# A change to a kernel

A Trainium2 kernel in raw Bass. Each change is traced through the code before it is run; then its result is given, and at the end why.

## The inputs

From the reference program:

~~~python
D_MODEL = 2048
BATCH = 1
SEQ = 256
DEPTH = 1
N_ATTN_HEADS = 8
HEAD_DIM = 128
ATTN_WIDTH = N_ATTN_HEADS * HEAD_DIM
POOL_WIDTH = D_MODEL - ATTN_WIDTH
POOL_WINDOWS = (2, 4, 8, 16)
N_POOL_GROUPS = len(POOL_WINDOWS)
POOL_GROUP_DIM = POOL_WIDTH // N_POOL_GROUPS
MIX_WIDTH = ATTN_WIDTH + POOL_WIDTH
IN_PROJ_WIDTH = 3 * ATTN_WIDTH + POOL_WIDTH
MOBA_BLOCK = 256
MOBA_TOPK = 3
Q_CHUNK = 32
ROT_DIM = HEAD_DIM // 4
ROPE_THETA = 500000.0
D_FF = 5632
EPS = 1e-6
NEG_INF = -1e30
MAX_POS_OFFSET = 1024
kernel_name = "hymba_moba_pool_macaron_layer"
_drawn_inputs = setup_inputs
def setup_inputs(seed: int = 0) -> dict:
    key = jax.random.key(seed)
    ks = jax.random.split(key, 20)
    f32 = jnp.float32
    def normal(k, shape, fan_in):
        return jax.random.normal(k, shape, f32) * (fan_in ** -0.5)
    def gain(k, shape):
        return 1.0 + 0.02 * jax.random.normal(k, shape, f32)
    x = jax.random.normal(ks[0], (BATCH, SEQ, D_MODEL), f32)
    offsets = jax.random.randint(ks[1], (BATCH, 1), 0, MAX_POS_OFFSET, dtype=jnp.int32)
    positions = (jnp.arange(SEQ, dtype=jnp.int32)[None, :] + offsets).astype(jnp.int32)
    return {
        "x": x,
        "positions": positions,
        "norm_ffn1": gain(ks[2], (DEPTH, D_MODEL)),
        "w1_gate": normal(ks[3], (DEPTH, D_MODEL, D_FF), D_MODEL),
        "w1_up": normal(ks[4], (DEPTH, D_MODEL, D_FF), D_MODEL),
        "w1_down": normal(ks[5], (DEPTH, D_FF, D_MODEL), D_FF),
        "norm_mix": gain(ks[6], (DEPTH, D_MODEL)),
        "w_in": normal(ks[7], (DEPTH, D_MODEL, IN_PROJ_WIDTH), D_MODEL),
        "pool_w": normal(ks[8], (DEPTH, N_POOL_GROUPS, POOL_GROUP_DIM, POOL_GROUP_DIM), POOL_GROUP_DIM),
        "pool_scale": 1.0 + 0.1 * jax.random.normal(ks[9], (DEPTH, POOL_WIDTH), f32),
        "w_out": normal(ks[10], (DEPTH, MIX_WIDTH, D_MODEL), MIX_WIDTH),
        "norm_ffn2": gain(ks[11], (DEPTH, D_MODEL)),
        "w2_gate": normal(ks[12], (DEPTH, D_MODEL, D_FF), D_MODEL),
        "w2_up": normal(ks[13], (DEPTH, D_MODEL, D_FF), D_MODEL),
        "w2_down": normal(ks[14], (DEPTH, D_FF, D_MODEL), D_FF),
        "norm_final": gain(ks[15], (D_MODEL,)),
    }
def setup_inputs(seed=0):
    import zlib
    import numpy as np
    out = dict(_drawn_inputs(seed))
    spreads = {}
    factors = {'norm_ffn1': 6.471, 'norm_mix': 5.027, 'norm_ffn2': 8.0, 'norm_final': 2.747}
    for name, (base, spread) in spreads.items():
        noise = np.random.default_rng([zlib.crc32(name.encode()), seed]).standard_normal(out[name].shape)
        drawn = base * np.exp(spread * noise) if base else spread * noise
        out[name] = __import__('jax').numpy.asarray(drawn.astype(out[name].dtype))
    for name, factor in factors.items():
        out[name] = (out[name] * factor).astype(out[name].dtype)
    return out
~~~

## The kernel

This version passes the check below. Parts that the changes do not touch are left out, as marked.

~~~python
from contextlib import ExitStack
import numpy as np
import concourse.bass as bass
from concourse import mybir
F32 = mybir.dt.float32
F32R = mybir.dt.float32r
I32 = mybir.dt.int32
ALU = mybir.AluOpType
ACT = mybir.ActivationFunctionType
AX_X = mybir.AxisListType.X
P = 128
D = 2048
S = 256
FF = 5632
# ... lines 15 to 19 left out
ROT = HD // 4
# ... lines 21 to 24 left out
KT = D // P
FT = FF // P
SB = 4
QCOLS = SB * P
GATE_SBS = FF // QCOLS
PIECE_K = 2
# ... lines 31 to 34 left out
FIRST_ORDER = tuple((part, n) for n in range(TURNED_BY_PE) for part in (GATE, UP)) \
# ... lines 36 to 39 left out
RAW_SLOTS = 4
SPLIT_SLOTS = 4
TURN = 2 * RAW_SLOTS
PIECE = PIECE_K * QCOLS
ROW_BLOCKS = D // QCOLS
BLOCK_PIECES = FT // PIECE_K
ROW_PIECES = ROW_BLOCKS * BLOCK_PIECES
GATE_TURNS = 2 * GATE_SBS * SB_PIECES // TURN
FFN_TURNS = GATE_TURNS + ROW_PIECES // TURN
MID_TURNS = 12
MID_TURN = FFN_TURNS
MID_PIECES = MID_TURNS * TURN
FAST_SBS = GATE_SBS - 1
PAIRS = 3
ORDER = ("F0", "G8", "G10", "G12", "G14", "F1", "B0", "G6", "B1", "F3", "U6", "T1", "B21", "F2", "T2",
# ... lines 55 to 61 stand in the diff
            "T4": ("g0", 2), "T3": ("u0", 0), "B22": ("u0", 2),
            "U8": ("u2", 0), "U10": ("u2", 2), "U12": ("u3", 0), "U14": ("u3", 2)}
NARROW = ("F2", "B0", "B1")
SLOT_OF = {"g1": 0, "u2": 0, "u1": 1, "u3": 1, "g2": 2, "g0": 2, "g3": 3, "u0": 3}
SECOND = ("g0", "u0", "u2", "u3")
LOADS = (("g1", -6), ("g2", -2), ("u1", -1), ("g3", 0), ("g0", 3), ("u0", 5), ("u2", 10), ("u3", 14))
SUMS = ("t1_far", "t3_far", "t2_far", "t4_far", "t1", "t2", "t4")
SPLIT_BEFORE = {"t1_far": "F0", "t2_far": "F1", "t1": "B1", "t2": "T1", "t4": "B21"}
SUM_FOR = {"F1": "t3_far", "F3": "t4_far", "T1": "t1", "T2": "t2", "T4": "t4"}
S5, S7, S2, S12 = range(4)
P1_BANK, N5_BANK, N7_BANK, R6_BANK = 4, 5, 6, 7
# ... lines 73 to 76 left out
ROW_BANKS = (4, 6, 0, 2, 6, 0)
ROW_ORDER = tuple((b, kc) for kcs in ((0, 1, 2), (3,)) for b in (Q0, V0) for kc in kcs) \
    + tuple((b, kc) for b in (K0, Q1, K1, V1) for kc in range(4))
ROW_ENDS = (14, 16, 24, 32, 40, 48)
QK_BLOCKS, V_BLOCKS = (Q0, K0, Q1, K1), (V0, V1)
# ... lines 82 to 93 left out
MIX_AT, MIXED_AT = 67, 71
MIX_GROUPS, MIX_BANKS = (2, 3, 0, 1), (6, 0, 0, 2)
MIX_WEIGHTS_AT = (60, 61)
POOLED_AT = {67: (3, 2), 69: (1, 0)}
GATE_BANK, UP_BANK = 0, 2
# ... lines 99 to 109 stand in the diff
TAIL_PIECES = 4
STORED = ((0, S, 1, 0), (QCOLS, 2 * QCOLS, 0, 1), (S, QCOLS, 2, 0), (3 * QCOLS, D, 3, 0),
          (2 * QCOLS, 3 * QCOLS, 0, 2))
SCALED_BY_ACT = (slice(QCOLS, 2 * QCOLS), slice(2 * QCOLS, 3 * QCOLS))
SCALED_BY_DVE = (slice(0, S), slice(S, QCOLS), slice(3 * QCOLS, D))
LAST_HALVES = (slice(3 * QCOLS, 3 * QCOLS + S), slice(3 * QCOLS + S, D))
ROOT_D = float(np.sqrt(D))
EARLY_MEAN_AT = 10
# ... lines 118 to 123 left out
def layer_kernel(nc, x, positions, norm_ffn1, w1_gate, w1_up, w1_down, norm_mix, w_in, pool_w,
                 pool_scale, w_out, norm_ffn2, w2_gate, w2_up, w2_down, norm_final,
                 c_ident, c_mask, c_ratio, c_freq, out):
    with ExitStack() as ctx:
        place = [(nc.sbuf_base + 31) // 32 * 32]
        def at(name, shape, dt, offset=None):
            size = 4
            for n in shape[1:]:
                size *= n
            if offset is None:
                offset = place[0]
                place[0] += (size + 31) // 32 * 32
            return nc.alloc_sbuf_tensor_at(name, shape, dt, offset=offset)
        fast_at = place[0]
        xr = at("xr", [P, 2, D], F32)
        act_at = place[0]
# ... lines 140 to 142 left out
        raw = at("raw", [P, RAW_SLOTS, 2 * PIECE], F32)
        w_hi = at("w_hi", [P, SPLIT_SLOTS, PIECE], F32R)
        w_lo = at("w_lo", [P, SPLIT_SLOTS, PIECE], F32R)
        gu = at("gu", [P, 2, QCOLS], F32)
# ... lines 147 to 149 left out
        gains = at("gains", [P, 3 * KT + 8], F32)
        r_col = at("r_col", [P, 2], F32)
        col_tmp = at("col_tmp", [P, 2, 2], F32)
        block_sums = at("block_sums", [P, 2, ROW_BLOCKS + 1], F32)
        early_sum = at("early_sum", [P, 2], F32)
        whole_sum = at("whole_sum", [P, 2], F32)
        assert place[0] <= nc.sbuf_usable_end
        turned = at("turned", [P, 2 * SB, SB, SQ], F32, h_at + (FT - SB) * 2 * S * 4)
        squared = at("squared", [P, SB, 2 * SB, SQ], F32, h_at + (FT - 2) * 2 * S * 4)
        last_turned = at("last_turned", [P, 2 * SB, SB, SQ], F32, act_at)
# ... lines 160 to 165 stand in the diff
        out_rows = at("out_rows", [P, 2, D], F32, act_at)
        out_gain = at("out_gain", [P, D], F32, act_at + 2 * D * 4)
        end = place[0]
        place[0] = h_at + KT * 2 * S * 4
        qk = at("qk", [P, 2 * HEADS, S], F32)
        mix_hi = at("mix_hi", [P, GROUPS, 2, 2 * P], F32R, h_at + KT * 2 * S * 4)
        mix_lo = at("mix_lo", [P, GROUPS, 2, 2 * P], F32R, h_at + (KT + SB) * 2 * S * 4)
        pooled = at("pooled", [P, 2 * GROUPS, 2 * S], F32R, act_at + SB * 2 * S * 4)
# ... lines 174 to 199 left out
        banks = ctx.enter_context(nc.psum_tensor("banks", [P, 8, 512], F32))
        def sem(name):
            return ctx.enter_context(nc.semaphore(name))
        x_landed = [sem(f"x_landed{j}") for j in range(KT // 2)]
        raw_landed = [sem(f"raw_landed{j}") for j in range(RAW_SLOTS)]
# ... lines 205 to 207 left out
        half_landed = [sem(f"half_landed{j}") for j in range(RAW_SLOTS)]
# ... lines 209 to 212 left out
        hi_ready = sem("hi_ready")
        lo_ready = sem("lo_ready")
        piece_used = sem("piece_used")
# ... lines 216 to 220 left out
        act_hi_ready = sem("act_hi_ready")
        act_ready = sem("act_ready")
        silu_ready = sem("silu_ready")
        product_ready = sem("product_ready")
        h_squared = sem("h_squared")
# ... lines 226 to 228 left out
        x_restored = sem("x_restored")
        whole_act_ready = sem("whole_act_ready")
        form_step = sem("form_step")
        raw_forms_ready = sem("raw_forms_ready")
# ... lines 233 to 238 stand in the diff
        h_turned = sem("h_turned")
        h_hi_ready = sem("h_hi_ready")
        h_ready = sem("h_ready")
        block_added = sem("block_added")
# ... lines 243 to 294 left out
        ffns = [
            dict(gate=w1_gate, up=w1_up, down=w1_down, turn=0, first=0, sb=0, norm=0,
                 added=0, fast=0),
# ... lines 298 to 306 left out
        def raw_slot(chunk, shift):
            return (SLOT_OF[chunk] + shift) % RAW_SLOTS
        def width_of(name):
            return QCOLS if name in NARROW else PIECE
        def fast_raw(name, shift):
            if name == "F1":
                near = raw_slot("g1", shift)
                return raw[:, near:near + 2, 0:QCOLS]
            chunk, tile = CHUNK_OF[name]
            return raw[:, raw_slot(chunk, shift), tile * QCOLS:tile * QCOLS + width_of(name)]
        def fast_split(part, p, shift):
            slot = (p + shift) % SPLIT_SLOTS
# ... lines 319 to 324 stand in the diff
        @block.sync
        def _(sp):
            def load(dst, src, first, c, wait=True):
                if wait:
                    sp.wait_ge(lo_ready, first + 2 * c - 2 * RAW_SLOTS + 2)
                sp.dma_start(dst, src).then_inc(raw_landed[c % RAW_SLOTS], 16)
            def load_wide(w, kc, col, first, c, wait=True):
                load(raw[:, c % RAW_SLOTS, :].rearrange("p (t n) -> p t n", n=QCOLS),
                     w[kc * 4 * P:(kc + 1) * 4 * P, bass.ds(col, QCOLS)]
                     .rearrange("(t p) n -> p t n", p=P), first, c, wait)
# ... lines 335 to 339 left out
            def load_fast(f, i, shift):
                first = fast_first(f, i)
                for chunk, free in LOADS:
                    slot, kc = raw_slot(chunk, shift), int(chunk[1])
                    part = "gate" if chunk[0] == "g" else "up"
                    sp.wait_ge(lo_ready, first + free)
                    sp.dma_start(raw[:, slot, :].rearrange("p (t n) -> p t n", n=QCOLS),
                                 f[part][kc * 4 * P:(kc + 1) * 4 * P, QCOLS:]
                                 [:, bass.ds((i - 1) * QCOLS, QCOLS)]
                                 .rearrange("(t p) n -> p t n", p=P)).then_inc(raw_landed[slot], 16)
# ... lines 350 to 352 left out
            def load_start():
# ... lines 354 to 357 left out
                def half_chunk(p):
                    part, n = FIRST_ORDER[p]
                    if p >= TURN:
                        sp.wait_ge(lo_ready, p - TURN + 1)
                    sp.dma_start(raw[:, p // 2 % RAW_SLOTS, p % 2 * PIECE:(p % 2 + 1) * PIECE]
# ... lines 363 to 365 left out
                      .then_inc((half_landed, raw_landed)[p % 2][p // 2 % RAW_SLOTS], 16)
                sp.dma_start(ident[:, :], c_ident).then_inc(first_const_landed, 16)
                x_pair(0)
                sp.dma_start(raw[:, 0, 0:QCOLS], w1_gate[0:P, 0:QCOLS]).then_inc(first_tile_landed, 16)
# ... lines 370 to 378 left out
                for n, g in enumerate((norm_mix, norm_ffn2)):
                    sp.dma_start(gain_rows[n * KT:(n + 1) * KT, :],
                                 g.rearrange("l (k p) -> (l k) p", p=P)).then_inc(const_landed, 16)
                sp.dma_start(gain_rows[2 * KT:2 * KT + 8, :],
                             pool_scale.rearrange("l (k p) -> (l k) p", p=P))\
                  .then_inc(const_landed, 16)
                x_pair(5)
                for p in range(TURN, 2 * TURN):
# ... lines 387 to 395 stand in the diff
                        sp.wait_ge(lo_ready, first - 1)
                    if c in RESTORE_AT:
                        if c == RESTORE_AT[0]:
                            sp.wait_ge(product_ready, f["sb"] + GATE_SBS)
                        n = RESTORE_AT.index(c)
# ... lines 401 to 407 stand in the diff
                else:
                    load_gate_up_by_block(f)
                with sp.Fori(0, FAST_SBS // 2) as m:
                    load_fast(f, 2 * m + 1, 0)
                    load_fast(f, 2 * m + 2, 2)
                load_down(f)
                if f["turn"] == 0:
                    for c in range(4 * MID_TURNS):
                        sb, kc = c // 4, c % 4
                        if c < 24:
                            b, kc = ROW_ORDER[c]
# ... lines 419 to 423 left out
            for t in range(2):
                for a, b, by_dve, by_act in STORED:
                    if by_dve:
                        sp.wait_ge(row_scaled_dve, 3 * t + by_dve)
                    else:
                        sp.wait_ge(row_scaled_act, 2 * t + by_act)
                    sp.dma_start(out[t * P:(t + 1) * P, a:b],
                                 out_rows[:, t, a:b]).then_inc(out_stored, 16)
            sp.wait_ge(out_stored, 10 * 16)
        @block.tensor
        def _(pe):
            def multiply(first, p, bank, tiles, width, operand):
                s = p % SPLIT_SLOTS
                pe.wait_ge(lo_ready, first + p + 1)
                for b in range(width // P):
                    cols = [slice(j * width + b * P, j * width + (b + 1) * P)
# ... lines 440 to 443 left out
                    for j, k in enumerate(tiles):
                        mm = pe.matmul(banks[:, bank + b, 0:S], w_lo[:, s, cols[j]],
# ... lines 446 to 448 left out
            def rows_of(t, s, bank, operand, tiles, first, last):
                dst = banks[:, bank + t, :]
                hi, lo = slice(t * P, (t + 1) * P), slice(S + t * P, S + (t + 1) * P)
                for j, k in enumerate(tiles):
                    w = slice(j * QCOLS, (j + 1) * QCOLS)
                    pe.matmul(dst, operand[:, k, hi], w_hi[:, s, w], start=k == first, stop=False)
                    pe.matmul(dst, operand[:, k, lo], w_hi[:, s, w], start=False, stop=False)
                    mm = pe.matmul(dst, operand[:, k, hi], w_lo[:, s, w], start=False,
                                   stop=k == last)
                return mm
            def multiply_rows(begin, p, bank, operand, tiles, first, last):
                pe.wait_ge(lo_ready, begin + p + 1)
                for t in range(2):
                    mm = rows_of(t, p % SPLIT_SLOTS, bank, operand, tiles, first, last)
                mm.then_inc(piece_used, 1)
# ... lines 464 to 528 left out
            def add_product(bank, hi, lo, s, j, first, last):
                dst, w = banks[:, bank, :], slice(j * QCOLS, (j + 1) * QCOLS)
                pe.matmul(dst, hi, w_hi[:, s, w], start=first, stop=False)
                pe.matmul(dst, lo, w_hi[:, s, w], start=False, stop=False)
                return pe.matmul(dst, hi, w_lo[:, s, w], start=False, stop=last)
# ... lines 534 to 539 left out
            def form_products(slot, form, bank, last):
                for j in range(2):
                    mm = form_product(slot, j, form, j, bank, False, last and j == 1)
                return mm
            def fast_piece(name, slot):
# ... lines 545 to 558 left out
                if name in ("B21", "T4"):
                    t = 0 if name == "B21" else 1
                    for j in range(2):
                        mm = tile_product(slot, j, 2 + j, t, GATE_BANK + t, False, j == 1)
# ... lines 563 to 571 left out
                k, bank = int(name[1:]), GATE_BANK if name[0] == "G" else UP_BANK
                for t in range(2):
                    first = {"G8": t == 1, "U6": True}.get(name, False)
                    mm = rows_of(t, slot, bank, act, (k, k + 1), k if first else KT,
                                 k + 1 if name == "U14" else KT)
                return mm
            def fast_gate_up(f, i, shift):
                first, fi = fast_first(f, i), f["sb"] + i
                pe.wait_ge(silu_ready, fi)
                for p, name in enumerate(ORDER):
                    pe.wait_ge(lo_ready, first + p + 1)
                    if name == "F1":
                        pe.wait_ge(forms_ready, f["fast"] // FAST_SBS + 1)
                    if name == "U6":
                        pe.wait_ge(product_ready, fi)
                    fast_piece(name, (p + shift) % SPLIT_SLOTS).then_inc(piece_used, 1)
            def gate_up_by_block(f):
                for c, (part, kc) in enumerate(BY_BLOCK):
                    pe.wait_ge(act_ready, f["norm"] * KT + 4 * (kc + 1))
                    for n in (2 * kc, 2 * kc + 1):
# ... lines 592 to 622 stand in the diff
                if hd >= 2:
                    pe.wait_ge(scores_masked, hd - 1)
                for t, (a, b) in enumerate(KEYS):
                    mm = pe.matmul(banks[:, 4 + hd % 2, a:b], qk[:, hd, t * P:(t + 1) * P],
                                   qk[:, HEADS + hd, 0:b - a], start=True, stop=True)
                mm.then_inc(scores_ready, 1)
            def head_turn(hd):
# ... lines 630 to 634 left out
                for j in range(3):
                    mm = pe.transpose(banks[:, 2, j * P:(j + 1) * P],
                                      probs[:, hd % 2, j * P:(j + 1) * P], ident[:, :])
                mm.then_inc(probs_turned, 1)
# ... lines 639 to 650 left out
            def mix_groups():
# ... lines 652 to 654 left out
                for g in MIX_GROUPS:
                    pe.wait_ge(pooled_lo_ready, 2 if g >= 2 else 4)
                    for db in range(2):
# ... lines 658 to 660 left out
                        for c in range(2):
# ... lines 662 to 666 left out
                            mm = pe.matmul(dst, mix_lo[:, g, c, d], pooled[:, k, 0:S], start=False,
                                           stop=c == 1)
                        mm.then_inc(pool_mixed, 1)
            def spread_r():
# ... lines 671 to 673 left out
                for t in range(2):
                    mm = pe.matmul(banks[:, 3, t * P:(t + 1) * P], ones[:, :], diag[:, t, :],
# ... lines 676 to 744 left out
        def _(act_e):
            def round_piece(turn, first, p, fresh=False):
                s = p % SPLIT_SLOTS
                if fresh:
                    act_e.wait_ge((half_landed, raw_landed)[p % 2][p // 2 % RAW_SLOTS],
                                  (p // TURN + 1) * 16)
                elif p % 2 == 0:
                    act_e.wait_ge(raw_landed[(p // 2) % RAW_SLOTS], (turn + p // TURN + 1) * 16)
                if not (fresh and p < SPLIT_SLOTS):
                    act_e.wait_ge(piece_used, first + p - SPLIT_SLOTS + 1)
                off = p % 2 * PIECE
                act_e.activation(w_hi[:, s, :], raw[:, (p // 2) % RAW_SLOTS, off:off + PIECE],
                                 ACT.Copy).then_inc(hi_ready, 1)
# ... lines 758 to 769 left out
            def feed_block(norm, nb, src=x_block):
                act_e.wait_ge(block_turned, ROW_BLOCKS * (norm - 1) + nb + 2)
                for kk in range(4):
                    feed_tile(norm, 4 * nb + kk, src[:, kk, :])
            def square_block(norm, nb):
                count = 2 * ROW_BLOCKS * norm + 2 * nb
                for t in range(2):
                    if count + t >= 2:
                        act_e.wait_ge(block_squared, count + t - 1)
                    act_e.activation(gu[:, t, :], xr[:, t, nb * QCOLS:(nb + 1) * QCOLS], ACT.Square,
                                     accum_out=block_sums[:, t, nb:nb + 1]).then_inc(block_squared, 1)
# ... lines 781 to 846 left out
            def round_forms(f):
                act_e.wait_ge(raw_forms_ready, 2 * (f["fast"] // FAST_SBS + 1))
                act_e.activation(forms[:, 0, :, :, :], raw_forms[:, :, :, :],
                                 ACT.Copy).then_inc(forms_hi_ready, 1)
            def round_fast(turn, first, nth, p, shift):
                name = ORDER[p]
                act_e.wait_ge(piece_used, first + p - SPLIT_SLOTS + 1)
                if name in SUM_FOR:
                    act_e.wait_ge(summed, len(SUMS) * nth + SUMS.index(SUM_FOR[name]) + 1)
                elif name == "T3":
                    act_e.wait_ge(t3_landed, 16 * (nth + 1))
                else:
                    chunk = CHUNK_OF[name][0]
                    act_e.wait_ge(raw_landed[raw_slot(chunk, shift)],
                                  (turn + (2 if chunk in SECOND else 1)) * 16)
                act_e.activation(fast_split(w_hi, p, shift), fast_raw(name, shift),
                                 ACT.Copy).then_inc(hi_ready, 1)
            def copy_p1(first, fi):
                act_e.wait_ge(piece_used, first + ORDER.index("B1") + 1)
                act_e.wait_ge(product_ready, fi)
                act_e.activation(folds[:, 1, :], banks[:, P1_BANK, :],
                                 ACT.Copy).then_inc(p1_copied, 1)
            def silu_fast(merges):
                act_e.wait_ge(folded, merges + 1)
                for t in range(2):
                    ins = act_e.activation(gu[:, t, :], gu[:, t, :], ACT.Silu,
                                           scale=r_col[:, t:t + 1])
                ins.then_inc(silu_ready, 1)
            def fast_gate_up(f, i, shift):
                turn, first, fi = f["turn"] + 2 * i, fast_first(f, i), f["sb"] + i
                nth = f["fast"] + i - 1
                for p, name in enumerate(ORDER):
                    round_fast(turn, first, nth, p, shift)
                    if name == COPY_P1_AT:
                        copy_p1(first, fi)
# ... lines 882 to 905 stand in the diff
                for n, cols in enumerate(LAST_HALVES):
                    act_e.wait_ge(last_added, 2 * t + n + 1)
                    act_e.activation(gu[:, t, n * S:(n + 1) * S], xr[:, t, cols], ACT.Square,
                                     accum_out=block_sums[:, t, ROW_BLOCKS - 1 + n:ROW_BLOCKS + n])\
# ... lines 910 to 913 left out
                act_e.activation(col_tmp[:, 0, t:t + 1], block_sums[:, t, ROW_BLOCKS:], ACT.Sqrt,
                                 bias=early_sum[:, t:t + 1]).then_inc(roots_ready, 1)
                act_e.wait_ge(r_ready, 4 + t)
                act_e.wait_ge(block_gained, 2 * ROW_BLOCKS - 2)
# ... lines 918 to 920 left out
            def middle():
                for p in range(MID_PIECES):
# ... lines 923 to 937 left out
                    if p == SQUARE_AT:
                        act_e.wait_ge(block_added, 2 * ROW_BLOCKS)
# ... lines 940 to 1028 left out
        def _(dve):
            def split_piece(first, p):
                s = p % SPLIT_SLOTS
                dve.wait_ge(hi_ready, first + p + 1)
                off = p % 2 * PIECE
                dve.tensor_tensor(w_lo[:, s, :], raw[:, (p // 2) % RAW_SLOTS, off:off + PIECE],
                                  w_hi[:, s, :].bitcast(F32), ALU.subtract).then_inc(lo_ready, 1)
# ... lines 1036 to 1047 left out
            def feed_block(norm, nb, src=x_block):
                for kk in (0, 2):
                    feed_pair(norm, 4 * nb + kk, [src[:, kk + j, :] for j in range(2)])
# ... lines 1051 to 1058 left out
            def turn_block(nb, added, step, steps, dst=x_block):
                dve.wait_ge(block_added, added)
                ins = turn_squares(dst, xr[:, :, nb * QCOLS:(nb + 1) * QCOLS],
                                   16 // steps * step, 16 // steps)
                if step == steps - 1:
                    ins.then_inc(block_turned, 1)
# ... lines 1065 to 1098 left out
            def add_block(nb, bank, weight, used):
                dve.wait_ge(piece_used, used)
                for t in range(2):
                    row = xr[:, t, nb * QCOLS:(nb + 1) * QCOLS]
                    dve.scalar_tensor_tensor(row, banks[:, bank + t, :], weight, row,
                                             ALU.mult, ALU.add).then_inc(block_added, 1)
# ... lines 1105 to 1256 left out
            def fold_v_n5_n7():
                dve.tensor_tensor(folds[:, 1, :], banks[:, N7_BANK, :], folds[:, 0, :],
                                  ALU.add).then_inc(folded, 1)
            def fast_gate_up(f, i, shift):
                turn, first, fi = f["turn"] + 2 * i, fast_first(f, i), f["sb"] + i
                nth = f["fast"] + i - 1
                for p, name in enumerate(ORDER):
# ... lines 1264 to 1281 left out
                    elif name == "U8":
                        fold_c11(first, nth)
                        fold_v(first, nth)
                    elif name == "T3":
                        fold_v_n5(nth)
                    elif name == "U12":
                        fold_v_n7(first, nth)
                    elif name == "B22":
                        fold_c21(nth)
# ... lines 1291 to 1318 stand in the diff
                dve.tensor_reduce(col_tmp[:, 1, :], block_sums[:, :, 0:ROW_BLOCKS - 1], AX_X,
                                  ALU.add).then_inc(sums_added, 1)
                dve.wait_ge(sums_added, 4)
                dve.tensor_scalar(early_sum[:, :], col_tmp[:, 1, :], D * EPS, None,
                                  ALU.add).then_inc(sum_begun, 1)
            def gain_block(nb):
                dve.wait_ge(out_gain_landed, 16)
                dve.wait_ge(block_added, ffns[1]["added"] + 2 * nb + 2)
                cols = slice(nb * QCOLS, (nb + 1) * QCOLS)
                for t in range(2):
                    dve.scalar_tensor_tensor(out_rows[:, t, cols], xr[:, t, cols], 2 * ROOT_D,
                                             out_gain[:, cols], ALU.mult,
                                             ALU.mult).then_inc(block_gained, 1)
                if nb == 0:
                    last = out_gain[:, SCALED_BY_DVE[2]]
                    dve.tensor_scalar(last, last, 2 * ROOT_D, None,
                                      ALU.mult).then_inc(last_gain_scaled, 1)
            def last_rows(t):
                nb = ROW_BLOCKS - 1
                dve.wait_ge(tail_half, t + 1)
                for n, cols in enumerate(LAST_HALVES):
                    dve.scalar_tensor_tensor(
                        xr[:, t, cols], banks[:, DOWN_BANKS[nb] + t, n * S:(n + 1) * S], 0.5,
                        xr[:, t, cols], ALU.mult, ALU.add).then_inc(last_added, 1)
                early, whole = early_sum[:, t:t + 1], whole_sum[:, t:t + 1]
# ... lines 1344 to 1346 left out
                dve.tensor_tensor(early, early, block_sums[:, t, nb:nb + 1],
                                  ALU.add).then_inc(sum_begun, 1)
                dve.wait_ge(last_squared, 2 * t + 2)
                dve.wait_ge(sum_begun, 2 + t)
                dve.tensor_tensor(whole, block_sums[:, t, nb + 1:nb + 2], early,
                                  ALU.add).then_inc(whole_ready, 1)
# ... lines 1353 to 1361 left out
                early_cols, next_cols, last = SCALED_BY_DVE
# ... lines 1363 to 1645 left out
~~~

## The check

Each version is built for the chip and then run in the instruction-level simulator with its race detector on. The run must end, and the outputs must be finite and agree with the reference within bounds. A version can fail by a data race, a semaphore race, a deadlock, NaN or inf, wrong values, a read of memory that it has not written, or a refusal by the build. The simulator fills memory that was never written with NaN and refuses most reads of bytes that still belong to an earlier tile.

## Change 1, to the kernel above

~~~diff
--- before.py
+++ after.py
@@ -55,7 +55,30 @@
          "T4", "U8", "T3", "U10", "U12", "B22", "U14")
 FAST_PIECES = len(ORDER)
 GATE_PIECES = (GATE_SBS - FAST_SBS) * 2 * SB_PIECES + FAST_SBS * FAST_PIECES
-MID_FIRST = GATE_PIECES + ROW_PIECES
+UNITS = 6
+DOWN_CHUNKS = tuple((0, kc) for kc in range(3, 7)) \
+    + tuple(chunk for i in range(UNITS)
+            for chunk in (("unit", i), *(((0, 2 * i + 7), (0, 2 * i + 8)) if i < 2 else
+                                         ((1, 2 * i - 1), (1, 2 * i))))) \
+    + tuple((nb, kc) for nb in (2, 3) for kc in range(FT // 4))
+DOWN_PIECES = tuple((c, half) for c in range(4) for half in range(2)) \
+    + tuple((c + dc, part) for c in range(4, 4 + 3 * UNITS, 3)
+            for dc, part in ((0, "F0"), (1, 0), (0, "F1"), (0, "F2"), (1, 1), (0, "F3"),
+                             (2, 0), (2, 1))) \
+    + tuple((c, half) for c in range(4 + 3 * UNITS, len(DOWN_CHUNKS)) for half in range(2))
+DOWN_COUNT = len(DOWN_PIECES)
+DOWN_LAST = tuple(max(p for p, piece in enumerate(DOWN_PIECES) if piece[0] == c)
+                  for c in range(len(DOWN_CHUNKS)))
+PAIR_PIECES = 8 + 8 * UNITS
+ROW_FORMS_AT = (5, 20, 36)
+ROW_LAST_H_AT = 16
+ROW_P1_AT = 54
+FOLD_AT = 4
+BLOCK_TURNS_AT = (2 * BLOCK_PIECES + 8, 2 * BLOCK_PIECES + 18, 3 * BLOCK_PIECES + 6)
+BLOCK_FEEDS = ((2, 17), (3, 5), (3, 15))
+BLOCK_SQUARES = ((2, 9), (2, 13), (3, 7))
+BLOCK_GAINS = ((2, 10), (2, 14), (3, 6))
+MID_FIRST = GATE_PIECES + DOWN_COUNT
 CHUNK_OF = {"F0": ("g1", 0), "F2": ("u1", 1), "F3": ("g1", 0), "G6": ("g1", 2), "U6": ("u1", 2),
             "G8": ("g2", 0), "G10": ("g2", 2), "G12": ("g3", 0), "G14": ("g3", 2),
             "B0": ("g0", 0), "B1": ("g0", 1), "B21": ("g0", 2), "T1": ("g0", 0), "T2": ("g0", 0),
@@ -99,11 +122,10 @@
 BY_BLOCK = tuple((part, kc) for blocks in ((0, 1, 2), (3,)) for part in ("gate", "up")
                  for kc in blocks)
 DOWN_BANKS = (0, 2, 0, 2)
-FEED_AT, SQUARE_AT, ADD_AT = 6, 7, 3
-TURN_H_AT, TURN_STEPS, ROUND_AT, SILU_AT = 4, 8, 12, 12
+SQUARE_AT, ADD_AT = 7, 3
+TURN_H_AT, TURN_STEPS, SILU_AT = 4, 8, 12
 EXCHANGED = 16 * 16
 RESTORE_AT = (6, 7, 8, 9)
-BLOCK_FEED_AT = 13
 FORMS_AT = 13
 LAST_TURN_AT, LAST_FEED_AT = 4, 12
 SQ = 32
@@ -160,6 +182,8 @@
         forms = at("forms", [P, 2, 4, PAIRS, P], F32R, fast_at)
         whole = at("whole", [P, 2 * PAIRS, 2, P], F32, h_at + 24 * 2 * S * 4)
         folds = at("folds", [P, 2, QCOLS], F32, fast_at + 2 * 4 * PAIRS * P * 4)
+        row_forms = at("row_forms", [P, 2, 4, UNITS, P], F32R, act_at + 4 * 2 * S * 4)
+        raw_row_forms = at("raw_row_forms", [P, 4, 2, P], F32, act_at + 2 * 2 * S * 4)
         raw_forms = at("raw_forms", [P, 4, PAIRS, P], F32, h_at + 20 * 2 * S * 4)
         last_block = at("last_block", [P, SB, S], F32, h_at + (FT - SB) * 2 * S * 4)
         x_block = at("x_block", [P, SB, S], F32, act_at + 12 * 2 * S * 4)
@@ -233,6 +257,14 @@
         forms_hi_ready = sem("forms_hi_ready")
         forms_ready = sem("forms_ready")
         p1_copied = sem("p1_copied")
+        row_whole_ready = sem("row_whole_ready")
+        row_form_step = sem("row_form_step")
+        raw_row_forms_ready = sem("raw_row_forms_ready")
+        row_forms_hi_ready = sem("row_forms_hi_ready")
+        row_forms_ready = sem("row_forms_ready")
+        row_summed = sem("row_summed")
+        row_p1_copied = sem("row_p1_copied")
+        row_folded = sem("row_folded")
         fold_step = sem("fold_step")
         merged = sem("merged")
         folded = sem("folded")
@@ -319,6 +351,24 @@
             if ORDER[p] == "F1":
                 return part[:, slot, :].rearrange("p (t n) -> p t n", n=QCOLS)
             return part[:, slot, 0:width_of(ORDER[p])]
+        def net(f):
+            return f["sb"] // GATE_SBS
+        def down_raw(p):
+            c, part = DOWN_PIECES[p]
+            chunk = raw[:, c % RAW_SLOTS, :]
+            if part in ("F0", "F3"):
+                return chunk.rearrange("p (k n) -> p k n", k=2)[:, :, 0:QCOLS]
+            if part == "F2":
+                return chunk[:, 3 * QCOLS:]
+            half = 0 if part == "F1" else part
+            return chunk[:, half * PIECE:(half + 1) * PIECE]
+        def down_split(half, p):
+            part, slot = DOWN_PIECES[p][1], half[:, p % SPLIT_SLOTS, :]
+            if part in ("F0", "F3"):
+                return slot.rearrange("p (t n) -> p t n", n=QCOLS)
+            return slot[:, 0:QCOLS] if part == "F2" else slot
+        def block_at(p):
+            return 2 + (p - PAIR_PIECES) // BLOCK_PIECES, (p - PAIR_PIECES) % BLOCK_PIECES
         def mixed_sums(g, db):
             return banks[:, MIX_BANKS[g] + db, 0:S]
         block = ctx.enter_context(nc.Block())
@@ -387,9 +437,9 @@
                     half_chunk(p)
             def load_down(f):
                 first = f["first"] + GATE_PIECES
-                for c in range(ROW_PIECES // 2):
-                    if f["turn"] and c == 10:
-                        sp.wait_ge(piece_used, first)
+                for c, (nb, kc) in enumerate(DOWN_CHUNKS):
+                    if f["turn"] and c == 26:
+                        sp.wait_ge(piece_used, first + PAIR_PIECES - 2)
                         sp.dma_start(out_gain[:, :], norm_final.rearrange("(o d) -> o d", o=1)
                                      .broadcast_to((P, D))).then_inc(out_gain_landed, 16)
                     if c == 1:
@@ -401,7 +451,19 @@
                         cols = slice(n * QCOLS, (n + 1) * QCOLS)
                         sp.dma_start(xr[:, :, cols], (x_saved if f["turn"] else x)[:, cols]
                                      .rearrange("(t p) n -> p t n", p=P)).then_inc(x_restored, 16)
-                    load_wide(f["down"], c % (FT // 4), c // (FT // 4) * QCOLS, first, c)
+                    if c < RAW_SLOTS:
+                        sp.wait_ge(lo_ready, first + 2 * c - 2 * RAW_SLOTS + 2)
+                    else:
+                        sp.wait_ge(lo_ready, first + DOWN_LAST[c - RAW_SLOTS] + 1)
+                    if nb == "unit":
+                        rows, cols = slice(2 * kc * P, 2 * (kc + 1) * P), slice(0, 2 * QCOLS)
+                    else:
+                        rows = slice(4 * kc * P, 4 * (kc + 1) * P)
+                        cols = slice(nb * QCOLS, (nb + 1) * QCOLS)
+                    sp.dma_start(raw[:, c % RAW_SLOTS, :]
+                                 .rearrange("p (t n) -> p t n", n=cols.stop - cols.start),
+                                 f["down"][rows, cols].rearrange("(t p) n -> p t n", p=P))\
+                      .then_inc(raw_landed[c % RAW_SLOTS], 16)
             for f in ffns:
                 if f["turn"] == 0:
                     load_start()
@@ -592,31 +654,56 @@
                         multiply_rows(f["first"], 2 * c + n % 2,
                                       GATE_BANK if part == "gate" else UP_BANK, act,
                                       (2 * n, 2 * n + 1), 0, KT - 1)
+            def h_product(slot, j, k, t, bank, first, last):
+                return add_product(bank, h[:, k, t * P:(t + 1) * P],
+                                   h[:, k, S + t * P:S + (t + 1) * P], slot, j, first, last)
+            def row_form_product(slot, j, form, i, bank, first, last):
+                return add_product(bank, row_forms[:, 0, form, i, :], row_forms[:, 1, form, i, :],
+                                   slot, j, first, last)
+            def unit_piece(part, i, slot):
+                begins, ends = i == 0, i == UNITS - 1
+                if part == "F0":
+                    h_product(slot, 0, 2 * i, 0, P1_BANK, begins, ends)
+                    return h_product(slot, 1, 2 * i + 1, 0, GATE_BANK, False, ends)
+                if part == "F1":
+                    row_form_product(slot, 0, S5, i, N5_BANK, begins, ends)
+                    return row_form_product(slot, 1, S7, i, N7_BANK, begins, ends)
+                if part == "F2":
+                    return row_form_product(slot, 0, S12, i, UP_BANK, begins, False)
+                row_form_product(slot, 0, S2, i, R6_BANK, begins, ends)
+                return h_product(slot, 1, 2 * i + 1, 1, GATE_BANK + 1, False, ends)
+            def down_rows(t, p, nb, kc, half):
+                k = 4 * kc + 2 * half
+                begin = (12, (FT, 12)[t], 0, 0)[nb]
+                return rows_of(t, p % SPLIT_SLOTS, DOWN_BANKS[nb], h, (k, k + 1), begin,
+                               FT if nb == 0 else FT - 1)
             def down(f):
                 first, sb = f["first"] + GATE_PIECES, f["sb"] + GATE_SBS
-                for p in range(ROW_PIECES):
-                    nb, n = p // BLOCK_PIECES, p % BLOCK_PIECES
-                    tiles, bank = (2 * n, 2 * n + 1), DOWN_BANKS[nb]
-                    if n == 0:
-                        if nb == 0:
-                            pe.wait_ge(silu_ready, sb)
-                        elif nb == 1:
-                            pe.wait_ge(product_ready, sb)
-                        else:
-                            pe.wait_ge(block_added, f["added"] + 2 * (nb - 1))
+                pe.wait_ge(silu_ready, sb)
+                for p, (c, part) in enumerate(DOWN_PIECES):
+                    nb, kc = DOWN_CHUNKS[c]
                     if nb == 0:
-                        pe.wait_ge(h_ready, f["sb"] + (2 * n + 1) // SB + 1)
-                    if f["turn"] == 0 or p < ROW_PIECES - TAIL_PIECES:
-                        multiply_rows(first, p, bank, h, tiles, 0, FT - 1)
+                        pe.wait_ge(h_ready, f["sb"] + kc + 1)
+                    if nb == "unit" and kc == 0 and part == "F2":
+                        pe.wait_ge(product_ready, sb)
+                    if nb == "unit" and part == "F1":
+                        pe.wait_ge(row_forms_ready, len(ROW_FORMS_AT) * net(f) + kc // 2 + 1)
+                    if nb in (2, 3) and kc == 0 and part == 0:
+                        pe.wait_ge(block_added, f["added"] + 2 * (nb - 1))
+                    pe.wait_ge(lo_ready, first + p + 1)
+                    if nb == "unit":
+                        unit_piece(part, kc, p % SPLIT_SLOTS).then_inc(piece_used, 1)
+                    elif f["turn"] == 0 or p < DOWN_COUNT - TAIL_PIECES:
+                        for t in range(2):
+                            mm = down_rows(t, p, nb, kc, part)
+                        mm.then_inc(piece_used, 1)
                     else:
-                        pe.wait_ge(lo_ready, first + p + 1)
-                        mm = rows_of(0, p % SPLIT_SLOTS, bank, h, tiles, 0, FT - 1)
+                        mm = down_rows(0, p, nb, kc, part)
                 if f["turn"]:
                     mm.then_inc(tail_half, 1)
-                    for p in range(ROW_PIECES - TAIL_PIECES, ROW_PIECES):
-                        n = p % BLOCK_PIECES
-                        mm = rows_of(1, p % SPLIT_SLOTS, DOWN_BANKS[3], h, (2 * n, 2 * n + 1), 0,
-                                     FT - 1)
+                    for p in range(DOWN_COUNT - TAIL_PIECES, DOWN_COUNT):
+                        c, part = DOWN_PIECES[p]
+                        mm = down_rows(1, p, *DOWN_CHUNKS[c], part)
                     mm.then_inc(tail_half, 1)
             def head_scores(hd):
                 pe.wait_ge(qk_ready, 2 if hd < 4 else 4)
@@ -882,24 +969,48 @@
                     if name == ROUND_FAST_AT:
                         round_h(fi - 1, SB * i - SB, turned)
                 silu_fast(merges_of(f, i))
+            def round_down(turn, f, first, p):
+                c, part = DOWN_PIECES[p]
+                act_e.wait_ge(raw_landed[c % RAW_SLOTS], (turn + c // RAW_SLOTS + 1) * 16)
+                act_e.wait_ge(piece_used, first + p - SPLIT_SLOTS + 1)
+                if part in ("F1", "F3"):
+                    act_e.wait_ge(row_summed, 4 * (UNITS * net(f) + DOWN_CHUNKS[c][1])
+                                  + (2 if part == "F1" else 4))
+                act_e.activation(down_split(w_hi, p), down_raw(p), ACT.Copy).then_inc(hi_ready, 1)
+            def round_row_forms(f, n):
+                act_e.wait_ge(raw_row_forms_ready, len(ROW_FORMS_AT) * net(f) + n + 1)
+                act_e.activation(row_forms[:, 0, :, 2 * n:2 * n + 2, :], raw_row_forms[:, :, :, :],
+                                 ACT.Copy).then_inc(row_forms_hi_ready, 1)
+            def copy_row_p1(f, first):
+                act_e.wait_ge(piece_used, first + DOWN_PIECES.index((1 + 3 * UNITS, "F0")) + 1)
+                act_e.wait_ge(raw_row_forms_ready, len(ROW_FORMS_AT) * (net(f) + 1))
+                act_e.activation(gu[:, 0, :], banks[:, P1_BANK, :],
+                                 ACT.Copy).then_inc(row_p1_copied, 1)
             def down(f):
                 turn, first = f["turn"] + GATE_TURNS, f["first"] + GATE_PIECES
                 sb = f["sb"] + GATE_SBS
-                for p in range(ROW_PIECES):
-                    nb, n = p // BLOCK_PIECES, p % BLOCK_PIECES
-                    round_piece(turn, first, p)
-                    if p == ROUND_AT:
+                for p in range(DOWN_COUNT):
+                    round_down(turn, f, first, p)
+                    if p - 2 in ROW_FORMS_AT:
+                        round_row_forms(f, ROW_FORMS_AT.index(p - 2))
+                    if p == ROW_LAST_H_AT:
                         round_h(sb - 1, FT - SB, last_turned)
+                    if p == ROW_P1_AT:
+                        copy_row_p1(f, first)
                     if f["turn"] and p == 19:
                         act_e.wait_ge(ones_ready, 1)
                         act_e.activation(col_tmp[:, 1, :], ones[:, 0:2],
                                          ACT.Sqrt).then_inc(sqrt_loaded, 1)
-                    if nb and n == BLOCK_FEED_AT and f["turn"] == 0:
+                    if p < PAIR_PIECES:
+                        continue
+                    if f["turn"] == 0 and block_at(p) in BLOCK_FEEDS:
                         act_e.wait_ge(gains_ready, 2)
-                        feed_block(1, nb - 1)
-                    if nb and n == SQUARE_AT:
-                        act_e.wait_ge(block_added, f["added"] + 2 * nb)
-                        square_block(f["norm"] + 1, nb - 1)
+                        feed_block(1, BLOCK_FEEDS.index(block_at(p)))
+                    if block_at(p) in BLOCK_SQUARES:
+                        nb = BLOCK_SQUARES.index(block_at(p))
+                        act_e.wait_ge(block_added, f["added"] + 2 * nb + 2)
+                        act_e.wait_ge(row_folded, 8 * (net(f) + 1))
+                        square_block(f["norm"] + 1, nb)
             def last_rows(t):
                 if t == 0:
                     act_e.wait_ge(block_squared, 2 * ROW_BLOCKS * 4 - 2)
@@ -1291,28 +1402,130 @@
                     elif name == "U14":
                         fold_v_n5_n7()
                         split_h(fi - 1, SB * i - SB, turned)
+            def split_down(first, p):
+                dve.wait_ge(hi_ready, first + p + 1)
+                dve.tensor_tensor(down_split(w_lo, p), down_raw(p),
+                                  down_split(w_hi, p).bitcast(F32),
+                                  ALU.subtract).then_inc(lo_ready, 1)
+            row_form_steps = [0]
+            def make_row_forms(f, n):
+                def stepped(ins):
+                    row_form_steps[0] += 1
+                    ins.then_inc(row_form_step, 1)
+                    dve.wait_ge(row_form_step, row_form_steps[0])
+                done = len(ROW_FORMS_AT) * net(f) + n
+                tiles = slice(4 * n, 4 * n + 4)
+                dve.wait_ge(h_ready, f["sb"] + n + 1)
+                dve.wait_ge(row_forms_ready, done)
+                if n == 0:
+                    dve.wait_ge(h_squared, f["sb"] + GATE_SBS)
+                    dve.wait_ge(piece_used, f["first"] + GATE_PIECES)
+                whole = gu[:, :, :].rearrange("p a (b n) -> p (a b) n", n=S)
+                dve.tensor_tensor(whole, h[:, tiles, 0:S].bitcast(F32),
+                                  h[:, tiles, S:2 * S].bitcast(F32),
+                                  ALU.add).then_inc(row_whole_ready, 1)
+                dve.wait_ge(row_whole_ready, done + 1)
+                pairs = gu[:, :, :].rearrange("p i (k t n) -> p i k t n", k=2, t=2)
+                a11, a21 = (pairs[:, :, 0, t, :] for t in range(2))
+                a12, a22 = (pairs[:, :, 1, t, :] for t in range(2))
+                s5, s7, s2, s12 = (raw_row_forms[:, m, :, :] for m in range(4))
+                stepped(dve.tensor_tensor(s5, a21, a22, ALU.subtract))
+                stepped(dve.tensor_tensor(s2, a11, s5, ALU.subtract))
+                stepped(dve.tensor_tensor(s7, a21, a11, ALU.subtract))
+                dve.tensor_tensor(s12, a12, s2, ALU.subtract).then_inc(raw_row_forms_ready, 1)
+            def split_row_forms(f, n):
+                done = len(ROW_FORMS_AT) * net(f) + n
+                dve.wait_ge(row_forms_hi_ready, done + 1)
+                dve.wait_ge(raw_row_forms_ready, done + 1)
+                dve.tensor_tensor(row_forms[:, 1, :, 2 * n:2 * n + 2, :], raw_row_forms[:, :, :, :],
+                                  row_forms[:, 0, :, 2 * n:2 * n + 2, :].bitcast(F32),
+                                  ALU.subtract).then_inc(row_forms_ready, 1)
+            def add_row_sums(f, first, p):
+                c, part = DOWN_PIECES[p]
+                done = 4 * (UNITS * net(f) + DOWN_CHUNKS[c][1])
+                w11, w12, w21, w22 = (raw[:, c % RAW_SLOTS, n * QCOLS:(n + 1) * QCOLS]
+                                      for n in range(4))
+                dve.wait_ge(lo_ready, first + p + 1)
+                if part == "F0":
+                    dve.tensor_tensor(w11, w11, w12, ALU.add).then_inc(row_summed, 1)
+                    dve.wait_ge(row_summed, done + 1)
+                    dve.tensor_tensor(w12, w12, w22, ALU.add).then_inc(row_summed, 1)
+                else:
+                    dve.wait_ge(row_summed, done + 2)
+                    dve.tensor_tensor(w11, w11, w22, ALU.add).then_inc(row_summed, 1)
+                    dve.wait_ge(row_summed, done + 3)
+                    dve.tensor_tensor(w21, w21, w11, ALU.add).then_inc(row_summed, 1)
+            def fold_rows(f, n):
+                done = 8 * net(f) + 2 * n
+                rows = [[xr[:, t, nb * QCOLS:(nb + 1) * QCOLS] for nb in range(2)] for t in range(2)]
+                low, high = gu[:, 0, :], gu[:, 1, :]
+                def add_half(row, part, weight):
+                    return dve.scalar_tensor_tensor(row, part, weight, row, ALU.mult, ALU.add)
+                dve.wait_ge(block_added, f["added"] + 4)
+                dve.wait_ge(row_folded, done)
+                if n == 0:
+                    dve.wait_ge(row_p1_copied, net(f) + 1)
+                    add_half(rows[0][0], low, 0.5).then_inc(row_folded, 1)
+                    dve.wait_ge(row_folded, done + 1)
+                    dve.tensor_tensor(low, banks[:, R6_BANK, :], low,
+                                      ALU.subtract).then_inc(row_folded, 1)
+                elif n == 1:
+                    dve.tensor_tensor(high, banks[:, N5_BANK, :], low,
+                                      ALU.add).then_inc(row_folded, 1)
+                    dve.wait_ge(row_folded, done + 1)
+                    dve.tensor_tensor(low, banks[:, N7_BANK, :], low,
+                                      ALU.add).then_inc(row_folded, 1)
+                elif n == 2:
+                    add_half(rows[0][1], high, 0.5).then_inc(row_folded, 1)
+                    add_half(rows[1][0], low, -0.5).then_inc(row_folded, 1)
+                else:
+                    dve.tensor_tensor(high, banks[:, N7_BANK, :], high,
+                                      ALU.add).then_inc(row_folded, 1)
+                    dve.wait_ge(row_folded, done + 1)
+                    add_half(rows[1][1], high, 0.5).then_inc(row_folded, 1)
             def down(f):
                 first, sb = f["first"] + GATE_PIECES, f["sb"] + GATE_SBS
-                for p in range(ROW_PIECES):
-                    nb, n = p // BLOCK_PIECES, p % BLOCK_PIECES
-                    split_piece(first, p)
+                for p, (c, part) in enumerate(DOWN_PIECES):
+                    split_down(first, p)
                     if p == ADD_AT:
                         merge(first, merges_of(f, GATE_SBS))
                         merged_product(sb - 1, merges_of(f, GATE_SBS))
                     if p == TURN_H_AT:
                         square_h(sb - 1)
-                    if p == ROUND_AT + 1:
+                    if part in ("F0", "F1"):
+                        add_row_sums(f, first, p)
+                    if p in ROW_FORMS_AT:
+                        make_row_forms(f, ROW_FORMS_AT.index(p))
+                    if p - 3 in ROW_FORMS_AT:
+                        split_row_forms(f, ROW_FORMS_AT.index(p - 3))
+                    if p == ROW_LAST_H_AT + 1:
                         split_h(sb - 1, FT - SB, last_turned)
-                    if nb and n == ADD_AT:
-                        dve.wait_ge(x_restored, (f["sb"] // GATE_SBS + 1) * 16 * len(RESTORE_AT))
-                        add_block(nb - 1, DOWN_BANKS[nb - 1], 0.5, first + BLOCK_PIECES * nb)
-                    if nb and f["turn"] == 0 and 0 <= n - ADD_AT - 1 < TURN_STEPS:
-                        turn_block(nb - 1, 2 * nb, n - ADD_AT - 1, TURN_STEPS)
-                    if nb and f["turn"] == 0 and n == BLOCK_FEED_AT:
-                        feed_block(1, nb - 1)
-                    if nb and f["turn"] and n == FEED_AT:
-                        gain_block(nb - 1)
-                    if f["turn"] and nb == ROW_BLOCKS - 1 and n == EARLY_MEAN_AT:
+                    if p < PAIR_PIECES:
+                        continue
+                    nb, n = block_at(p)
+                    if (nb, n) == (2, 0):
+                        dve.wait_ge(x_restored, (net(f) + 1) * 16 * len(RESTORE_AT))
+                        add_block(0, DOWN_BANKS[0], 0.5, first + PAIR_PIECES - 2)
+                    if (nb, n) == (2, ADD_AT):
+                        add_block(1, DOWN_BANKS[1], 0.5, first + PAIR_PIECES)
+                    if (nb, n) == (3, ADD_AT):
+                        add_block(2, DOWN_BANKS[2], 0.5, first + PAIR_PIECES + BLOCK_PIECES)
+                    if nb == 2 and FOLD_AT <= n < FOLD_AT + 4:
+                        fold_rows(f, n - FOLD_AT)
+                    if f["turn"] == 0:
+                        for b, begin in enumerate(BLOCK_TURNS_AT):
+                            step_n = nb * BLOCK_PIECES + n - begin
+                            if 0 <= step_n < TURN_STEPS:
+                                dve.wait_ge(row_folded, 8 * (net(f) + 1))
+                                if b:
+                                    dve.wait_ge(act_ready, KT + 4 * b)
+                                turn_block(b, 2 * b + 2, step_n, TURN_STEPS)
+                        if (nb, n) in BLOCK_FEEDS:
+                            feed_block(1, BLOCK_FEEDS.index((nb, n)))
+                    elif (nb, n) in BLOCK_GAINS:
+                        dve.wait_ge(row_folded, 8 * (net(f) + 1))
+                        gain_block(BLOCK_GAINS.index((nb, n)))
+                    if f["turn"] and (nb, n) == (3, EARLY_MEAN_AT):
                         begin_sum()
             def begin_sum():
                 dve.wait_ge(block_squared, 2 * ROW_BLOCKS * 3 + 2 * ROW_BLOCKS - 2)
~~~

### Trace

**Step 1, the hunks in order.**
- Constants: `UNITS`, `DOWN_CHUNKS`, `DOWN_PIECES`, `DOWN_LAST`, `PAIR_PIECES`, position tables; `MID_FIRST` changes.
- `FEED_AT`, `ROUND_AT`, `BLOCK_FEED_AT` removed.
- Aliases `row_forms` and `raw_row_forms` in the `act` region.
- Eight semaphores.
- Helpers `net`, `down_raw`, `down_split`, `block_at`.
- SP `load_down`: unit chunks, new slot waits, the `out_gain` load at c == 26.
- PE `down`: units into banks 4, 5, 6, 7, 0, 1, 2.
- ACT `down`: rounding, forms, P1 copy, moved squares and feeds.
- DVE `down`: splits, in-place sums in `raw`, forms from `gu`, folds into `xr`.

**Step 2, counts.** Chunks: 4 + 6·3 + 22 = 44, so each raw slot gets 11 loads, equal to `ROW_PIECES // TURN` = 88/8. Pieces: 8 + 48 + 44 = 100; 100 % 4 = 0, so split slots keep phase. `PAIR_PIECES` = 56. Tile coverage: units take tiles 0..11; block 0 has kc 3..6, then 7, 8 (i = 0) and 9, 10 (i = 1); block 1 has 3, 4 at i = 2 up to 9, 10 at i = 5. Every tile appears once. The second FFN's `first` is in left-out lines and is not judged.

**Step 3, algebra.** A unit chunk holds W11 W12 W21 W22 in quarters. F0 takes quarters 0 and 2, then w11 = W11+W12 and w12 = W12+W22. F1 uses both, then w11 = W11+W12+W22 and w21 = W21+w11. F3 uses those; F2 uses W22. Forms: S5 = A21−A22, S2 = A11−S5, S7 = A21−A11, S12 = A12−S2. With V = R6−P1:
- C12 = S12·W22 + N5 + V expands to A11W12 + A12W22.
- C21 = A22·w21 − (N7+V) expands to A21W11 + A22W21.
- C22 = N5+N7+V expands to A21W12 + A22W22.

The folds add `high` = N5+V to rows[0][1], −`low` = −(N7+V) to rows[1][0], N7+`high` to rows[1][1] and P1 to rows[0][0], each by 0.5. The view of `gu` places tile 2i+k, token half t at `pairs[:, i, k, t]`, matching a11..a22, and m = 0..3 matches S5, S7, S2, S12.

**Step 4, could a sum overwrite weights still being read?** F0's sum first waits `lo_ready, first + p + 1`, which follows the ACT read through `hi_ready`. ACT F1 waits row_summed 4i+2 and F3 waits 4i+4. Between the two F0 sums `done + 1` protects w12; `done + 3` protects w11. Closed.

**Step 5, slot refill.** Chunk 4 (unit 0) has F0 at 8 and F3 at 13; chunk 8 waits lo_ready first+14. Pieces up to 13 need only chunks 0 to 5, so SP cannot block them. Chunk 43 waits for chunk 39's last piece. A later DMA cannot fill an ACT wait on `raw_landed`, since its issue needs the slot's last split. Mid chunk 0 waits MID_FIRST−6, which is 94 of 100: chunk 40 ends at piece 93.

**Step 6, accumulation starts and stops.** Bank 0 and bank 1 start at k = 12 (piece 0), with stop withheld by `FT`; unit 5's F0 and F3 stop them. Bank 2 starts in unit 0's F2 (piece 11), and `(FT, 12)[t]` prevents a second start for t = 0 at piece 30; bank 3 starts there. Both stop at k = 43, piece 55. Banks 4 to 7 start at i = 0 and stop at i = 5. The Trainium skill says a second first-flag clears the bits of the whole bank; none occurs inside a group.

**Step 7, are the banks free?** Bank 0 waits silu_ready; F2 waits product_ready before bank 2. N5 and N7 are first written at piece 10, behind row_forms_ready, whose making waited on h_squared of the last block. `add_block(0)` waits piece_used first+54, which covers F3 at piece 53. `add_block(1)` waits +56 and `add_block(2)` +78. PE at piece 56 waits for two block adds and piece 78 for four.

**Step 8, forms memory.** `row_forms` is 2·4·6·128·4 = 24576 bytes, tiles 4..15 of `act`; `raw_row_forms` is 4096 bytes, tiles 2..3; `last_turned` holds tiles 0..1. Is `act` still read by PE? `dve.wait_ge(piece_used, f["first"] + GATE_PIECES)` closes it, and ACT's write comes after raw_row_forms_ready. `x_block` overlays tiles 12..13: turning starts at (2, 8), after `add_block(1)` waited for 56 pieces. In the second FFN `out_gain` occupies tiles 8..11 and waits `first + PAIR_PIECES - 2` = 54, after the last form product at 53.

**Step 9, form schedule.** DVE makes at 5, ACT rounds at 7, DVE splits at 8; PE needs them at 10. The next are 20/22/23 for piece 26, and 36/38/39 for 42. The three `stepped` waits order s5, s2, s7 before s12. The n = 1 rewrite of raw forms waits row_forms_ready 1, after ACT's read. No cycle appears.

**Step 10, `gu`.** The first write waits h_squared for the last block. The body of `square_h` is left out, so its count is not judged. The P1 copy at piece 54 waits 49 pieces (unit 5's F0 is 48) and raw_row_forms_ready 3·(net+1), after the last form reads. Folds increment 2+2+2+2 = 8, each dependent pair with a wait. Squares write `gu` only after row_folded 8, first at (2, 9), while folds end at (2, 7).

**Step 11, turns and feeds.** Block 0 turns at (2, 8)..(2, 15) and feeds at (2, 17); block 1 turns (2, 18)..(3, 3) and feeds (3, 5); block 2 turns (3, 6)..(3, 13) and feeds (3, 15). Waits act_ready 20 and 24 protect `x_block`. The last `h` block rounds at 16 and splits at 17; PE needs it at 22. Gains at (3, 6) follow the add at (3, 3); early mean at (3, 10) follows the square at (3, 7).

**Step 12, tail and legality.** The tail is pieces 96..99, slots 0..3; ACT's largest wait there is piece_used first+96, which PE reaches. Each DVE fold has one PSUM tensor and one SBUF tensor, as allowed. The views have at most three free dimensions.

**Step 13, weighing.** No fault follows from the printed lines. The riskiest access is the `row_forms` write over `act`, closed by the piece_used wait on GATE_PIECES. The remaining risk lies in left-out users of removed constants and aliases. The forecast is that it passes.

Verdict before the run: it passes the check (chance of passing: 80 in 100).

### Result

The version passed the check. It also gave the right result on a Trainium2 chip.

## Why change 1 passed

A near version failed with a data race:

~~~text
RaceCondition: Single-core race (core 0)
WRITE(x_block_75) without proper synchronization with prior op READ(x_block_75) which is DVE instruction #620, but this WRITE is only synchronized with DVE instructions through #617.
[cut]
~~~

From that version to this one:

~~~diff
--- before.py
+++ after.py
@@ -124,8 +124,7 @@
 DOWN_BANKS = (0, 2, 0, 2)
 SQUARE_AT, ADD_AT = 7, 3
-TURN_H_AT, TURN_STEPS, ROUND_AT, SILU_AT = 4, 8, 12, 12
+TURN_H_AT, TURN_STEPS, SILU_AT = 4, 8, 12
 EXCHANGED = 16 * 16
 RESTORE_AT = (6, 7, 8, 9)
-BLOCK_FEED_AT = 13
 FORMS_AT = 13
 LAST_TURN_AT, LAST_FEED_AT = 4, 12
@@ -1454,7 +1453,7 @@
                 else:
                     dve.wait_ge(row_summed, done + 2)
+                    dve.tensor_tensor(w11, w11, w22, ALU.add).then_inc(row_summed, 1)
+                    dve.wait_ge(row_summed, done + 3)
                     dve.tensor_tensor(w21, w21, w11, ALU.add).then_inc(row_summed, 1)
-                    dve.wait_ge(row_summed, done + 3)
-                    dve.tensor_tensor(w11, w11, w22, ALU.add).then_inc(row_summed, 1)
             def fold_rows(f, n):
                 done = 8 * net(f) + 2 * n
@@ -1519,4 +1518,6 @@
                             if 0 <= step_n < TURN_STEPS:
                                 dve.wait_ge(row_folded, 8 * (net(f) + 1))
+                                if b:
+                                    dve.wait_ge(act_ready, KT + 4 * b)
                                 turn_block(b, 2 * b + 2, step_n, TURN_STEPS)
                         if (nb, n) in BLOCK_FEEDS:
~~~

The easiest break is reuse of `x_block`. `feed_block` reads it, then `turn_block` for the next block overwrites it on the same engine. The new tables put them in adjacent pieces: block 0 feeds at (2, 17) and block 1 turns from (2, 18); block 1 feeds at (3, 5) and block 2 turns from (3, 6).

`if b:` with `dve.wait_ge(act_ready, KT + 4 * b)` orders them, waiting for 20 and then 24. PE's `f["norm"] * KT + 4 * (kc + 1)` shows that counts of the same form mark a block's four tiles as ready.

The near version lacks this wait. The message gives a WRITE of `x_block_75` against a READ by DVE instruction #620, with synchronization only through #617. The pair is likely a `turn_block` write after the last `feed_block` reads; which block is not named. The message names DVE for the read, and `turn_block` issues its write on DVE too, so if that is the pair, program order on DVE does not count as synchronization. `row_folded` comes from earlier folds and does not cover the feed.

The near version also forms w21 before w11 receives W22. By the algebra, C21 then loses A22·W22, a wrong value the race hid (not run). The passing order, with `done + 3` between the sums, supplies that term. The chip run settles the result for this version only.

The trace in hindsight. The forecast was right. Step 11 decided it: "waits act_ready 20 and 24 protect `x_block`" names the very line the near version lacked. Step 3's algebra also recounts correctly, and confirms that w21 needs W22.

Step 6 is false at "`(FT, 12)[t]` prevents a second start for t = 0 at piece 30; bank 3 starts there". Unit 2 begins at piece 24 and its chunk (1, 3) supplies k = 12 at piece 25; piece 30 already belongs to (1, 4). The conclusion about starts is unchanged.

Step 12 is false at "Each DVE fold has one PSUM tensor and one SBUF tensor". The four `add_half` folds read `gu` and `xr`, both in SBUF; only the other four read a PSUM bank. No fold has two PSUM inputs, so the conclusion about legality is unchanged.

Step 2 left the second FFN's `first`, and step 10 the body of `square_h`, to left-out lines. The pass settles both doubts for this version in the simulator.

To carry over. When a reschedule brings the refill of a shared buffer close to its last read on the same VectorE queue, check for a wait or an explicit drain that covers that read, not merely program order or an older count.
